# A change to a kernel

A Trainium2 kernel in raw Bass. Each change is traced through the code before it is run; then its result is given, and at the end why.

## The inputs

From the reference program:

~~~python
D_MODEL = 1024
BATCH = 1
SEQ = 512
DEPTH = 1
DEC_BATCH = 8
DEC_SEQ = 1
PAST_LEN = 4096
PAGE_SIZE = 128
D_A = D_MODEL
D_B = D_MODEL
GROUP = 128
CONV_A_W = 31
CONV_B_W = 3
CONV_F_W = 3
D_FF = 2816
D_IN = 2 * D_A + 3 * D_B + 2 * D_MODEL
RMS_EPS = 1e-6
LN_EPS = 1e-5
kernel_name = "hybrid_conformer_shortconv_convffn_step"
_drawn_inputs = setup_inputs
def setup_inputs(seed: int = 0) -> dict:
    key = jax.random.key(seed)
    ks = jax.random.split(key, 24)
    f32 = jnp.float32
    nrm = lambda k, shape, s: (jax.random.normal(k, shape, f32) * s)
    return {
        "x_prompt": nrm(ks[0], (BATCH, SEQ, D_MODEL), 1.0),
        "x_sample": nrm(ks[1], (DEC_BATCH, DEC_SEQ, D_MODEL), 1.0),
        "state_conv_a": nrm(ks[2], (DEPTH, DEC_BATCH, CONV_A_W - 1, D_A), 0.5),
        "state_conv_b": nrm(ks[3], (DEPTH, DEC_BATCH, CONV_B_W - 1, D_B), 0.5),
        "state_conv_ffn": nrm(ks[4], (DEPTH, DEC_BATCH, CONV_F_W - 1, D_FF), 1.0),
        "g_mix": 1.0 + nrm(ks[5], (DEPTH, D_MODEL), 0.02),
        "w_in": nrm(ks[6], (DEPTH, D_MODEL, D_IN), D_MODEL ** -0.5),
        "conv_a_w": nrm(ks[7], (DEPTH, CONV_A_W, D_A), CONV_A_W ** -0.5),
        "conv_a_b": nrm(ks[8], (DEPTH, D_A), 0.02),
        "ln_a_g": 1.0 + nrm(ks[9], (DEPTH, D_A), 0.02),
        "ln_a_b": nrm(ks[10], (DEPTH, D_A), 0.02),
        "w_a_out": nrm(ks[11], (DEPTH, D_A, D_MODEL), D_A ** -0.5),
        "conv_b_w": nrm(ks[12], (DEPTH, CONV_B_W, D_B), CONV_B_W ** -0.5),
        "w_b_out": nrm(ks[13], (DEPTH, D_B, D_MODEL), D_B ** -0.5),
        "w_o": nrm(ks[14], (DEPTH, D_MODEL, D_MODEL), D_MODEL ** -0.5),
        "g_ffn": 1.0 + nrm(ks[15], (DEPTH, D_MODEL), 0.02),
        "w_up": nrm(ks[16], (DEPTH, D_MODEL, 2 * D_FF), D_MODEL ** -0.5),
        "conv_f_w": nrm(ks[17], (DEPTH, CONV_F_W, D_FF), CONV_F_W ** -0.5),
        "w_down": nrm(ks[18], (DEPTH, D_FF, D_MODEL), D_FF ** -0.5),
        "g_final": 1.0 + nrm(ks[19], (D_MODEL,), 0.02),
    }
def setup_inputs(seed=0):
    import zlib
    import numpy as np
    out = dict(_drawn_inputs(seed))
    spreads = {}
    factors = {'conv_a_b': 4.754, 'ln_a_g': 7.707, 'ln_a_b': 8.0, 'g_ffn': 2.911, 'g_final': 2.836}
    for name, (base, spread) in spreads.items():
        noise = np.random.default_rng([zlib.crc32(name.encode()), seed]).standard_normal(out[name].shape)
        drawn = base * np.exp(spread * noise) if base else spread * noise
        out[name] = __import__('jax').numpy.asarray(drawn.astype(out[name].dtype))
    for name, factor in factors.items():
        out[name] = (out[name] * factor).astype(out[name].dtype)
    return out
~~~

## The kernel

This version passes the check below. Parts that the changes do not touch are left out, as marked.

~~~python
from contextlib import ExitStack
import concourse.bass as bass
from concourse import mybir
P = 128
ALU = mybir.AluOpType
ACT = mybir.ActivationFunctionType
F32 = mybir.dt.float32
F32R = mybir.dt.float32r
X = mybir.AxisListType.X
RMS_EPS = 1e-6
LN_EPS = 1e-5
RING = 4
POOL_TAPS = 10
DVE_TAPS = (15, 2, 4)
START = 1
def build(nc, x_prompt, x_sample, state_a, state_b, state_f, g_mix, w_in, conv_a_w, conv_a_b, ln_a_g, ln_a_b,
          w_a_out, conv_b_w, w_b_out, w_o, g_ffn, w_up, conv_f_w, w_down, g_final,
          y_prompt, y_sample, a_prompt, b_prompt, f_prompt, a_sample, b_sample, f_sample):
    _, SEQ, D = x_prompt.shape
    B = x_sample.shape[0]
    WA, WB = conv_a_w.shape[1], conv_b_w.shape[1]
    FF = w_down.shape[1]
    KT = D // P
    FT = FF // P
    N = SEQ + B
    H = N // 2
    PADA, PADB = WA - 1, WB - 1
    TT = SEQ // P
    POOL_N, DVE_N = POOL_TAPS, sum(DVE_TAPS)
    TAP_CUTS = [sum(DVE_TAPS[:j]) for j in range(len(DVE_TAPS) + 1)]
    MIX_N = DVE_TAPS[0]
    assert POOL_N + DVE_N == WA
    assert KT == 8 and FT == 22 and WB == 3 and N % 4 == 0 and H <= 512
    C_WA, C_BA, C_LG, C_LB, C_GF, C_WB = 0, WA, WA + 1, WA + 2, WA + 3, WA + 4
    C_SB = C_WB + WB
    NC = C_SB + B * PADB
    CF_W = B * PADB
    NCF = CF_W + WB
    G_MIX, G_B, G_BOUT, G_GATE, G_AOUT, G_O, G_UP = 0, 32, 40, 48, 64, 72, 80
    G_DOWN = G_UP + 2 * FT
    KSPLIT = (6, 6, 5, 5)
    KFIRST = (0, 6, 12, 17)
    S_Q, S_V, S_M, S_H, S_G = 0, 8, 16, 24, 32
    SQUARE_STEPS = {2 + j: (2 * j, 2 * j + 1) for j in range(KT // 2)}
    ROOT_STEP = KT - 1
    with ExitStack() as ctx:
        def sb(name, shape, dt=F32, stack=ctx):
            return stack.enter_context(nc.sbuf_tensor(name, shape, dt))
        def sem(name):
            return ctx.enter_context(nc.semaphore(name))
        ident = sb("ident", [P, P])
# ... lines 52 to 66 left out
        UW = PADA + N
# ... lines 68 to 70 left out
        FREE = KT * (3 * N + UW) - 2 * (FT - KT) * N
# ... lines 72 to 77 left out
        gf_row = sb("gf_row", [P, D], F32, final)
        sq_junk = sb("sq_junk", [P, D], F32, final)
# ... lines 80 to 86 left out
        psum = ctx.enter_context(nc.psum_tensor("psum", [P, 8, 512], F32))
        uf = u[:, :, :].rearrange("p t n -> p (t n)")
# ... lines 89 to 93 left out
        T_BANK = [4, 0, 2, 4, 2]
        TOK = [(TT, B)] + [(t, P) for t in range(TT)]
        crow = [ybf[:, j * P:(j + 1) * P] for j in range(4)]
        CROWS = [P, P, KT * (C_SB - C_LG), P]
# ... lines 98 to 101 left out
        u0 = KT * UW - FREE
        frow = [uf[:, j * P:(j + 1) * P] for j in range(4)]
        FS, FW = CF_W * FT, WB * FT
        FCUT = 3 * P - FS
        FROWS = [P, P, P, FW - FCUT]
        assert 2 * P < FS < 3 * P and FS + FW <= 512
        rinv = uf[:, u0:u0 + N]
        up_n = uf[:, u0 + N:u0 + 2 * N]
        cst_f = uf[:, u0 + 2 * N:u0 + 2 * N + FT * NCF].rearrange("p (t c) -> p t c", c=NCF)
        s2_at = u0 + 2 * N + FT * NCF
        ssum = uf[:, s2_at:s2_at + N]
        y_sq = ssum[:, 0:(TT + 1) * KT].rearrange("p (t n) -> p t n", n=KT)
        assert s2_at + N + P <= KT * UW and 4 * P <= u0
        tail_f = cst[:, :, :].rearrange("p t c -> p (t c)")[:, 0:(PADB + B) * FT].rearrange("p (r t) -> p r t", t=FT)
        t0, t1, t2 = (tmp[:, k, :] for k in range(3))
        h_tmp = [t0, t1, t2, cx[:, PADB:PADB + N]]
        win = t0[:, 0:B * WA].rearrange("p (b k) -> p b k", k=WA)
        win_w = t1[:, 0:B * WA].rearrange("p (b k) -> p b k", k=WA)
        SH = B * PADA // 2
        assert SH == PADA * KT // 2
# ... lines 122 to 125 left out
        SUM_SPLIT = [(mid[:, 14, :], mid[:, 15, :]), (mid[:, 12, :], mid[:, 13, :]), (act[:, 14, :], act[:, 15, :])]
# ... lines 127 to 139 left out
        hi_done, lo_done, mm_done, evicted = sem("hi_done"), sem("lo_done"), sem("mm_done"), sem("evicted")
# ... lines 141 to 148 left out
            sem(n) for n in ("sum_zero", "vsum_done", "mean_done", "frow_turned", "cst_f_done"))
        centred, squared, ssum_done, var_done, var_eps, var_root, rinv_done = (
            sem(n) for n in ("centred", "squared", "ssum_done", "var_done", "var_eps", "var_root", "rinv_done"))
        yb_gated, v_norm, v_sig, v_affine, table_set = (sem(n) for n in ("yb_gated", "v_norm", "v_sig", "v_affine", "table_set"))
        first_up, conv_f, fg_tail, silu_done = sem("first_up"), sem("conv_f"), sem("fg_tail"), sem("silu_done")
        f_turned, f_staged = sem("f_turned"), sem("f_staged")
        y_turned, y_scaled, y_squared, y_sq_set, y_sum, y_stat, y_root, y_inv, y_done = (
            sem(n) for n in ("y_turned", "y_scaled", "y_squared", "y_sq_set", "y_sum", "y_stat", "y_root", "y_inv", "y_done"))
        y_done_sc = sem("y_done_sc")
        last_part, last_out, last_turned = sem("last_part"), sem("last_out"), sem("last_turned")
        old_out, state_out = sem("old_out"), sem("state_out")
        y_out = sem("y_out")
        def out_of(t):
            return t + 3
        def merged(i):
            return i + 3
        def summed(i, k):
            return (POOL_N - 1) * i + k + POOL_N
        def halves(ap):
            return ap.rearrange("p (a b) -> p a b", a=2)
        def tile(t, i, lo=0, hi=None):
            hi = t.shape[2] if hi is None else hi
            return t[:, bass.ds(i, 1), lo:hi].rearrange("p o n -> p (o n)")
        def scal(t, i, c):
            return t[:, bass.ds(i, 1), c:c + 1].rearrange("p o c -> p (o c)")
        def acc(s):
            return psum[:, 2 * (s % 2):2 * (s % 2) + 2, 0:H]
# ... lines 176 to 178 left out
        LAST = [(N0, N), (0, N0)]
        LAST_TILES = [(2, 3, TT), (0, 1)]
        def last_acc(part):
            lo, hi = LAST[part]
            return psum[:, 2 + part, 0:hi - lo]
        def last_tile(t):
            return psum[0:P if t < TT else B, (4, 0, 6, 7, 5)[t], 0:P]
        def kview(w, rows=None):
            w = w[0] if rows is None else w[0, rows[0]:rows[1], :]
            return w.rearrange("(k p) n -> p k n", p=P)
        wi = kview(w_in)
        COL = {"a_val": 0, "a_gate": D, "b_B": 2 * D, "b_C": 3 * D, "b_x": 4 * D, "g_A": 5 * D, "g_B": 6 * D}
        block = ctx.enter_context(nc.Block())
        @block.sync
        def _(sp):
            sp.dma_start(x_tok[TT], x_sample.rearrange("b s d -> (b s) d")).then_inc(x_in[TT], 16)
            feature_rows = lambda ap: ap.rearrange("r (t c) -> (r t) c", c=P)
            for t in range(TT):
                sp.dma_start(x_tok[t], x_prompt[0, t * P:(t + 1) * P, :]).then_inc(x_in[t], 16)
            def load(g, s, src, k=KT):
                sp.wait_ge(lo_done, g - (RING - 1))
                sp.dma_start(raw[:, s, 0:k, :], src).then_inc(raw_in[s], 16)
            def pairs(first, names, w, it):
                for s in range(4):
                    c = names[s % 2] + (s // 2) * P + 2 * P * it
                    load(first + s, s, w[:, :, bass.ds(c, P)])
            for s in range(RING):
                c = (COL["a_val"], COL["a_gate"])[s % 2] + (s // 2) * P
                sp.dma_start(raw[:, s, :, :], wi[:, :, c:c + P]).then_inc(raw_in[s], 16)
                if s == 1:
                    taps_a = feature_rows(conv_a_w[0])
                    sp.dma_start(crow[0], taps_a[0:P, :]).then_inc(rows_in, 16)
                    sp.dma_start(crow[1][0:KT * WA - P, :], taps_a[P:KT * WA, :]).then_inc(rows_in, 16)
                    sp.dma_start(crow[1][KT * WA - P:P, :], feature_rows(conv_a_b)).then_inc(rows_in, 16)
                    for r, n, src in ((C_LG, 1, ln_a_g), (C_LB, 1, ln_a_b), (C_GF, 1, g_ffn), (C_WB, WB, conv_b_w[0])):
                        sp.dma_start(crow[2][KT * (r - C_LG):KT * (r - C_LG + n), :], feature_rows(src)).then_inc(rows_in, 16)
                    sp.dma_start(crow[3], feature_rows(state_b[0].rearrange("b k c -> (b k) c"))).then_inc(rows_in, 16)
            pairs(G_MIX + 4, (COL["b_C"], COL["b_x"]), wi, 0)
            with sp.Fori(1, KT // 2) as it:
                pairs(G_MIX + 8 * it, (COL["a_val"], COL["a_gate"]), wi, it)
                pairs(G_MIX + 8 * it + 4, (COL["b_C"], COL["b_x"]), wi, it)
            def plain(first, w, col):
                with sp.Fori(0, KT // RING) as it:
                    for s in range(RING):
                        load(first + RING * it + s, s, w[:, :, bass.ds(col + s * P + RING * P * it, P)])
            for old, new in ((state_a, a_sample), (state_b, b_sample), (state_f, f_sample)):
                k = old.shape[2]
                sp.dma_start(new[0, :, 0:k - 1, :], old[0, :, 1:k, :]).then_inc(old_out, 16)
            for i in range(2):
                src = state_a[0].rearrange("b k c -> (b k) c")[:, i * P:(i + 1) * P]
                sp.dma_start(st_row[i], src.rearrange("(h p) c -> p h c", h=2)).then_inc(state_in[i], 16)
            plain(G_B, wi, COL["b_B"])
            plain(G_BOUT, kview(w_b_out), 0)
            with sp.Fori(0, KT // 2) as it:
                pairs(G_GATE + 4 * it, (COL["g_A"], COL["g_B"]), wi, it)
            plain(G_AOUT, kview(w_a_out), 0)
            plain(G_O, kview(w_o), 0)
            wu = kview(w_up)
            with sp.Fori(0, FT // 2) as it:
                pairs(G_UP + 4 * it, (0, FF), wu, it)
            wd = kview(w_down)
            with sp.Fori(0, KT) as n:
                for s in range(RING):
                    load(G_DOWN + RING * n + s, s,
                         wd[:, KFIRST[s]:KFIRST[s] + KSPLIT[s], bass.ds(P * n, P)], KSPLIT[s])
            stores = [(2, 0, D), (3, 0, D)] + [(t, half * D // 2, (half + 1) * D // 2) for t in (0, 1) for half in range(2)]
            for j, (t, lo, hi) in enumerate(stores):
                sp.wait_ge(y_done, j + 1)
                sp.dma_start(y_prompt[0, t * P:(t + 1) * P, lo:hi], y[:, t, lo:hi]).then_inc(y_out, 16)
            sp.wait_ge(y_out, 16 * (len(stores) + 1))
            sp.wait_ge(old_out, 16 * 3)
            sp.wait_ge(state_out, 16 * 8)
        @block.gpsimd
        def _(pool):
            pool.sem_inc(pool_sum, summed(0, 0))
            pool.memset(ident[:, :], 0.0).then_inc(ident_set, 1)
            pool.wait_ge(ident_set, 1)
            pool.affine_select(out=ident[:, :], in_=ident[:, :], compare_op=ALU.not_equal, fill=1.0, base=0,
                               pattern=[[-1, P]], channel_multiplier=1).then_inc(ident_set, 1)
            pool.memset(u[:, :, 0:PADA], 0.0).then_inc(const_set, 1)
            pool.memset(cx[:, 0:PADB], 0.0).then_inc(const_set, 1)
            pool.wait_ge(const_set, 2)
            for k in range(1, KT, 2):
                pool.wait_ge(h_hi, k + 1)
                pool.tensor_tensor(act[:, 2 * k + 1, :], h_tmp[k % 4], act[:, 2 * k, :], ALU.subtract).then_inc(h_lo_odd, 1)
            for i in range(KT):
                part = gate_a[:, i, 0:SEQ]
                for k in range(1, POOL_N):
                    pool.wait_ge(prod_in, POOL_N * i + k + 1)
                    pool.wait_ge(pool_sum, summed(i, k - 1))
                    pool.tensor_tensor(part, part, prods[:, k - 1, :], ALU.add).then_inc(pool_sum, 1)
        @block.scalar
        def _(sc):
            for started in (tail_b_done, win_done, fg_tail, silu_done, y_squared):
                sc.sem_inc(started, START)
            def hi_split(g, s, k=KT, first=False):
                if first:
                    sc.wait_ge(raw_in[s], 16)
                else:
                    sc.wait_ge(raw_in[s], (g - s) * (16 // RING) + 16)
                    sc.wait_ge(mm_done, g - (RING - 1))
                sc.activation(w_hi[:, s, 0:k, :], raw[:, s, 0:k, :], ACT.Copy).then_inc(hi_done, 1)
            def evict(g, s, out, func):
                sc.wait_ge(mm_done, g + 1)
                sc.wait_ge(evicted, out_of(g - 1))
                sc.activation(halves(out), acc(s), func).then_inc(evicted, 1)
            def act_hi_split(out, src, sem_, value, scale=None):
                sc.wait_ge(sem_, value)
                if scale is None:
                    sc.activation(out, src, ACT.Copy).then_inc(act_hi, 1)
                else:
                    sc.activation(out, src, ACT.Copy, scale=scale).then_inc(act_hi, 1)
# ... lines 291 to 315 left out
            def products(i, first, last):
                for k in range(first, last):
                    if k == 0:
                        sc.wait_ge(u_done, START + i + 1)
                        out = tile(gate_a, i, 0, SEQ)
                    else:
                        sc.wait_ge(pool_sum, summed(i - 1, k))
                        out = prods[:, k - 1, :]
                    sc.activation(out, tile(u, i, k, k + SEQ), ACT.Copy, scale=scal(cst, i, C_WA + k)).then_inc(prod_in, 1)
# ... lines 325 to 343 left out
            def load_state(i):
                src = state_a[0].rearrange("b k c -> (b k) c")[:, i * P:(i + 1) * P]
                sc.dma_start(st_row[i % 2], src.rearrange("(h p) c -> p h c", h=2)).then_inc(state_in[i % 2], 16)
# ... lines 347 to 350 left out
            def state_tile(i):
                sc.wait_ge(state_turned, i + 1)
                if i + 2 < KT:
                    load_state(i + 2)
                if i > 0:
                    sc.wait_ge(win_conv, START + 3 * i)
                sc.activation(win[:, :, 0:PADA], psum[:, 4, 0:B * PADA].rearrange("p (b k) -> p b k", k=PADA),
                              ACT.Copy).then_inc(win_done, 1)
                sc.activation(win[:, :, PADA:WA].rearrange("p b k -> p (b k)"), tile(u, i, PADA + SEQ, UW),
                              ACT.Copy).then_inc(win_done, 1)
            def b_step(i, s):
                state_tile(i)
                sc.wait_ge(pool_sum, summed(KT - 1, POOL_N - 1))
                act_hi_split(tile(mid, 2 * i), t2, evicted, out_of(G_B + i))
                hi_split(G_B + RING + i, s)
# ... lines 366 to 390 left out
            def gate_step(it, s):
                g = G_GATE + RING * it + s
                i = 2 * it + s // 2
                if s % 2 == 0:
                    evict(g, s, tile(gate_a, i), ACT.Sigmoid)
                else:
                    sc.wait_ge(yb_gated, START + i)
                    evict(g, s, t1, ACT.Sigmoid)
                hi_split(g + RING, s)
            def square(t):
                sc.wait_ge(centred, t + 1)
                if t > 0:
                    sc.wait_ge(ssum_done, START + t)
                sc.activation(t0, v[:, t, :], ACT.Square).then_inc(squared, 1)
            def sum_hi_split(n, src, done, value):
                sc.wait_ge(done, value)
                sc.activation(SUM_SPLIT[n][0], src, ACT.Copy).then_inc(sum_hi, 1)
            def swish(t):
                sc.wait_ge(v_norm, t + 1)
                sc.wait_ge(prod_done, START + t)
                sc.activation(t0, v[:, t, :], ACT.Sigmoid, scale=cst[:, t, C_LG:C_LG + 1],
                              bias=cst[:, t, C_LB:C_LB + 1]).then_inc(v_sig, 1)
                sc.activation(v[:, t, :], v[:, t, :], ACT.Identity, scale=cst[:, t, C_LG:C_LG + 1],
                              bias=cst[:, t, C_LB:C_LB + 1]).then_inc(v_affine, 1)
# ... lines 415 to 465 left out
            def up_steps(it, first=False):
                for s in range(RING):
# ... lines 468 to 470 left out
                    if s % 2 == 0:
                        if first and s == 0:
                            sc.wait_ge(first_up, 1)
                        else:
                            sc.wait_ge(evicted, out_of(g))
                        sc.activation(tail_f[:, :, bass.ds(i, 1)].rearrange("p r o -> p (r o)"),
                                      cx[:, SEQ:SEQ + PADB + B], ACT.Copy).then_inc(fg_tail, 1)
                        sc.wait_ge(conv_f, START + 6 * i + 6)
                        sc.wait_ge(prod_done, START + 2 * KT + i)
                        sc.activation(t1, t0, ACT.Silu).then_inc(silu_done, 1)
                    else:
                        act_hi_split(tile(act, 2 * i), t2, prod_done, START + 2 * KT + i + 1)
            up_steps(0, first=True)
            with sc.Fori(1, FT // 2) as it:
                up_steps(it)
            sc.wait_ge(mm_done, G_DOWN)
            sc.dma_start(gf_row[:, :], g_final.rearrange("(o d) -> o d", o=1).broadcast_to([P, D])).then_inc(gf_in, 16)
            nf, hb = PADB * FT, B // 2
            sc.wait_ge(act_lo, START + S_G + FT)
            for j in range(3):
                sc.wait_ge(f_turned, j + 1)
# ... lines 492 to 494 left out
                if j == 0:
                    sc.dma_start(f_prompt[0, 0].rearrange("r (t c) -> (r t) c", c=P), f_stage[j][0:n, :]).then_inc(state_out, 16)
                else:
                    sc.dma_start(f_sample[0, (j - 1) * hb:j * hb, PADB - 1, :].rearrange("b (t c) -> b t c", c=P),
                                 f_stage[j][0:n, :]).then_inc(state_out, 16)
            sc.activation(rs, ms, ACT.Sqrt).then_inc(table_set, 1)
            def y_square(n, par):
                for t in range(TT + 1):
                    rows = P if t < TT else B
                    src = psum[:, 4 + 2 * par, t * P:(t + 1) * P] if t < TT else psum[0:B, 5 + 2 * par, 0:P]
                    sc.activation(sq_junk[0:rows, t * P:(t + 1) * P], src, ACT.Square,
                                  accum_out=y_sq[0:rows, t, bass.ds(n, 1)]).then_inc(y_squared, 1)
            def down_split(n, s):
                hi_split(G_DOWN + RING * n + RING + s, s, KSPLIT[s])
            sc.wait_ge(y_sq_set, 1)
            for s in range(RING):
                down_split(0, s)
            with sc.Fori(0, KT // 2 - 1) as it:
                for par in range(2):
                    n = 2 * it + par
                    down_split(n + 1, 0)
                    sc.wait_ge(y_scaled, START + 2 * n + 2)
                    sc.wait_ge(y_squared, START + (TT + 1) * n)
                    down_split(n + 1, 1)
                    y_square(n, par)
                    down_split(n + 1, 2)
                    down_split(n + 1, 3)
            sc.wait_ge(y_scaled, START + 2 * (KT - 2) + 2)
            sc.wait_ge(y_squared, START + (TT + 1) * (KT - 2))
            y_square(KT - 2, 0)
            sc.wait_ge(y_squared, START + (TT + 1) * (KT - 1))
            def last_square(n, t):
                rows = P if t < TT else B
                sc.wait_ge(last_turned, n)
                sc.activation(sq_junk[0:rows, t * P:(t + 1) * P], last_tile(t), ACT.Square,
                              accum_out=y_sq[0:rows, t, KT - 1:KT]).then_inc(y_squared, 1)
            def last_root(n, t):
                sc.wait_ge(y_squared, START + (TT + 1) * (KT - 1) + n)
                sc.activation(rs[:, t:t + 1], y_sq[:, t, KT - 1:KT], ACT.Sqrt, scale=1.0 / D,
                              bias=ms[:, t:t + 1]).then_inc(y_root, 1)
            for n, t in enumerate(LAST_TILES[0]):
                last_square(n + 1, t)
            sc.wait_ge(y_stat, 1)
            for n, t in enumerate(LAST_TILES[0]):
                last_root(n + 1, t)
            sc.wait_ge(y_inv, 1)
            sc.wait_ge(y_scaled, START + 2 * (KT - 1) + 3)
            sc.activation(y[0:B, TT, :], y[0:B, TT, :], ACT.Copy, scale=rs[0:B, TT:TT + 1]).then_inc(y_done_sc, 1)
            sc.wait_ge(y_done_sc, 1)
# ... lines 544 to 549 left out
        def _(ve):
# ... lines 551 to 555 left out
            def lo_split(g, s, k=KT, first=False):
                ve.wait_ge(hi_done, g + 1)
                if not first:
                    ve.wait_ge(mm_done, g - (RING - 1))
                ve.tensor_tensor(w_lo[:, s, 0:k, :], raw[:, s, 0:k, :], w_hi[:, s, 0:k, :], ALU.subtract).then_inc(lo_done, 1)
            def act_lo_split(out, src, hi, a):
                ve.wait_ge(act_hi, a + 1)
                ve.tensor_tensor(out, src, hi, ALU.subtract).then_inc(act_lo, 1)
            def out_of_psum(g, t):
                ve.wait_ge(mm_done, g + 1)
                ve.wait_ge(evicted, out_of(t - 1))
            def copy_xT(j):
                t, n = TOK[j]
                ve.wait_ge(x_turned, j + 1)
                pair = T_BANK[t]
                ve.tensor_scalar(xT[:, :, t * P:t * P + n].rearrange("p (b k) n -> p b k n", b=2),
                                 psum[:, pair:pair + 2, :].rearrange("p b (k n) -> p b k n", k=4)[:, :, :, 0:n],
                                 1.0, None, ALU.mult).then_inc(xT_done, 1)
# ... lines 574 to 587 left out
            def copy_xT_half(t):
                ve.wait_ge(x_turned, t + 2)
                ve.tensor_scalar(xT[:, KT // 2:KT, t * P:(t + 1) * P], psum[:, T_BANK[t] + 1, :].rearrange("p (k n) -> p k n", k=4),
                                 1.0, None, ALU.mult).then_inc(xT_done, 1)
# ... lines 592 to 644 left out
            def narrow(i, out_main, out_side, w, w_c, state, s_c, done):
                for k in range(WB):
                    wk = scal(w, i, w_c + k)
                    side = cx[:, PADB + SEQ:PADB + N] if k == PADB else \
                        state[:, bass.ds(i, 1), s_c + k:s_c + B * PADB:PADB].rearrange("p o b -> p (o b)")
                    for j, (out, src) in enumerate(((out_main, cx[:, k:k + SEQ]), (out_side, side))):
                        if k == 0:
                            ve.tensor_scalar(out, src, wk, None, ALU.mult).then_inc(done, 1)
                        else:
                            ve.wait_ge(done, START + 6 * i + 2 * k + j - 1)
                            ve.scalar_tensor_tensor(out=out, in0=src, scalar=wk, in1=out, op0=ALU.mult,
                                                    op1=ALU.add).then_inc(done, 1)
# ... lines 657 to 721 left out
            def gate_step(it, s):
                g = G_GATE + RING * it + s
                if s % 2 == 1:
                    i = 2 * it + s // 2
                    ve.wait_ge(evicted, out_of(g))
                    ve.tensor_tensor(tile(y_b, i), tile(y_b, i), t1, ALU.mult).then_inc(yb_gated, 1)
                lo_split(g + RING, s)
            def square_sum(t, at):
                ve.wait_ge(squared, at + t + 1)
                ve.wait_ge(ssum_done, START + at + t)
                ve.tensor_tensor(ssum, ssum, t0, ALU.add).then_inc(ssum_done, 1)
            def sum_lo_split(n, src):
                ve.wait_ge(sum_hi, n + 1)
                ve.tensor_tensor(SUM_SPLIT[n][1], src, SUM_SPLIT[n][0], ALU.subtract).then_inc(sum_lo, 1)
            def root(n, eps):
                ve.wait_ge(var_done, n)
                ve.tensor_scalar(halves(rinv), stat_banks, eps, None, ALU.add).then_inc(var_eps, 1)
                ve.wait_ge(var_root, n)
                ve.reciprocal(rinv, rinv).then_inc(rinv_done, 1)
                ve.wait_ge(rinv_done, n)
# ... lines 742 to 800 left out
            def up_steps(it, first=False):
                for s in range(RING):
                    g = G_UP + RING * it + s
                    i = 2 * it + s // 2
                    if first and s == 0:
                        ve.wait_ge(evicted, out_of(g))
                        ve.tensor_tensor(cx[:, PADB:PADB + N], cx[:, PADB:PADB + N], rinv, ALU.mult).then_inc(first_up, 1)
                        out_of_psum(g + 1, g + 1)
                        ve.tensor_tensor(halves(up_n), acc(s + 1), halves(rinv), ALU.mult).then_inc(evicted, 1)
                        ve.wait_ge(first_up, 1)
                        narrow(i, t0[:, 0:SEQ], t0[:, SEQ:N], cst_f, CF_W, cst_f, 0, conv_f)
# ... lines 812 to 815 left out
                    if s % 2 == 0:
                        ve.wait_ge(fg_tail, START + i)
                        ve.wait_ge(conv_f, START + 6 * i)
                        ve.wait_ge(silu_done, START + i)
                        ve.tensor_tensor(halves(cx[:, PADB:PADB + N]), acc(s), halves(rinv), ALU.mult).then_inc(evicted, 1)
                        ve.wait_ge(evicted, out_of(g))
                        narrow(i, t0[:, 0:SEQ], t0[:, SEQ:N], cst_f, CF_W, cst_f, 0, conv_f)
                        lo_split(g + RING, s)
                    else:
                        if not first or s != 1:
                            ve.tensor_tensor(halves(up_n), acc(s), halves(rinv), ALU.mult).then_inc(evicted, 1)
                        ve.wait_ge(evicted, out_of(g))
                        ve.wait_ge(silu_done, START + i + 1)
                        ve.wait_ge(act_lo, START + S_G + i)
                        ve.tensor_tensor(t2, up_n, t1, ALU.mult).then_inc(prod_done, 1)
                        lo_split(g + RING, s)
                        act_lo_split(tile(act, 2 * i + 1), t2, tile(act, 2 * i), S_G + i)
            up_steps(0, first=True)
            with ve.Fori(1, FT // 2) as it:
                up_steps(it)
            def down_split(n, s):
                lo_split(G_DOWN + RING * n + RING + s, s, KSPLIT[s])
            def down_out(n, par):
                ve.wait_ge(mm_done, G_DOWN + RING * n + RING)
                ve.wait_ge(evicted, out_of(G_DOWN + n - 1))
                ve.wait_ge(y_turned, START + n)
                ve.tensor_tensor(halves((t0, t1)[par]), acc(par), halves(tile(xT, n)), ALU.add).then_inc(evicted, 1)
            def y_scale(n, par):
                ve.wait_ge(y_turned, START + n + 1)
                at = bass.ds(P * n, P)
                ve.tensor_tensor(y[:, 0:TT, at], psum[:, 4 + 2 * par, :].rearrange("p (t c) -> p t c", c=P),
                                 gf_row[:, at].rearrange("p (o c) -> p o c", o=1).broadcast_to([P, TT, P]),
                                 ALU.mult).then_inc(y_scaled, 1)
                ve.tensor_tensor(y[0:B, TT, at], psum[0:B, 5 + 2 * par, 0:P], gf_row[0:B, at], ALU.mult).then_inc(y_scaled, 1)
            ve.memset(y_sq, 1.0).then_inc(y_sq_set, 1)
            for s in range(RING - 1):
                down_split(0, s)
            down_out(0, 0)
            down_split(0, RING - 1)
            ve.wait_ge(gf_in, 16)
            with ve.Fori(0, KT // 2 - 1) as it:
                for par in range(2):
                    n = 2 * it + par
                    down_split(n + 1, 0)
                    y_scale(n, par)
                    down_split(n + 1, 1)
                    down_split(n + 1, 2)
                    down_out(n + 1, 1 - par)
                    down_split(n + 1, 3)
            y_scale(KT - 2, 0)
            def last_out_of(part, lo, hi):
                at = LAST[part][0]
                ve.wait_ge(last_part, part + 1)
                ve.tensor_tensor(t1[:, lo:hi], last_acc(part)[:, lo - at:hi - at], xT[:, KT - 1, lo:hi], ALU.add).then_inc(last_out, 1)
            def last_scale(t, n):
                rows = P if t < TT else B
                ve.wait_ge(y_squared, START + (TT + 1) * (KT - 1) + n)
                ve.tensor_tensor(y[0:rows, t, D - P:D], last_tile(t), gf_row[0:rows, D - P:D], ALU.mult).then_inc(y_scaled, 1)
            def last_root(n, roots, lo, hi):
                ve.wait_ge(y_root, roots)
                ve.reciprocal(rs[:, lo:hi], rs[:, lo:hi]).then_inc(y_inv, 1)
                ve.wait_ge(y_inv, n)
            def last_y(t, cols):
                ve.tensor_scalar(y[:, t, cols], y[:, t, cols], rs[:, t:t + 1], None, ALU.mult).then_inc(y_done, 1)
            last_out_of(0, N0, N)
            ve.wait_ge(y_squared, START + (TT + 1) * (KT - 1))
            ve.tensor_reduce(stat[:, 18:18 + TT + 1], y_sq[:, :, 0:KT - 1], X, ALU.add).then_inc(y_sum, 1)
            ve.wait_ge(y_sum, 1)
            ve.tensor_scalar(ms, stat[:, 18:18 + TT + 1], 1.0 / D, RMS_EPS, ALU.mult, ALU.add).then_inc(y_stat, 1)
            for n, t in enumerate(LAST_TILES[0]):
                last_scale(t, n + 1)
            last_root(1, 3, 2, TT + 1)
            ve.wait_ge(y_scaled, START + 2 * (KT - 1) + 3)
            for t in (2, 3):
                last_y(t, slice(0, D))
# ... lines 891 to 894 left out
            last_root(2, 5, 0, 2)
            ve.wait_ge(y_scaled, START + 2 * (KT - 1) + 5)
            for t in LAST_TILES[1]:
                for half in range(2):
                    last_y(t, slice(half * D // 2, (half + 1) * D // 2))
        @block.tensor
        def _(pe):
            pe.sem_inc(y_turned, START)
            def spread_rms(j):
                t, n = TOK[j]
                pe.wait_ge(diag_done, j + 1)
                pe.matmul(rms_inv[:, t * P:t * P + n], unit_row[0:n, :], diag[t][0:n, 0:n], start=True, stop=True).then_inc(rms_spread, 1)
            pe.wait_ge(ident_set, 2)
            pe.wait_ge(unit_set, 1)
            def warm(n, bank):
                for _ in range(n):
                    pe.transpose(psum[:, bank, 2 * P:3 * P], ident[:, :], ident[:, :])
            warm(8, 7)
            for j, (t, n) in enumerate(TOK):
# ... lines 914 to 921 left out
                if j == 0:
                    pe.wait_ge(gm_in, 16)
                    pe.transpose(psum[:, 6, 0:KT], gm_row, ident[0:KT, 0:KT]).then_inc(gm_turned, 1)
            pe.wait_ge(gm_set, 1)
            for j in range(TT):
# ... lines 927 to 931 left out
            def hi_pass(s, rhs, a, j, k, start):
                for part in range(2):
                    for h in range(2):
                        pe.matmul(a[:, h, :], w_hi[:, s, j, :], rhs[:, 2 * k + part, h * H:(h + 1) * H],
                                  start=start and part == 0, stop=False)
            def lo_pass(s, rhs, a, j, k, stop):
                for h in range(2):
                    last = pe.matmul(a[:, h, :], w_lo[:, s, j, :], rhs[:, 2 * k, h * H:(h + 1) * H], start=False, stop=stop)
                return last
            def unit(g, s, rhs, t=None, dst=None, ks=range(KT), first=True, final=True, done=None,
                     midway=None, early=None):
                t = g if t is None else t
                dst = s if dst is None else dst
                if first:
                    pe.wait_ge(evicted, out_of(t - 2))
                pe.wait_ge(hi_done, g + 1)
                a = psum[:, 2 * (dst % 2):2 * (dst % 2) + 2, 0:H]
                end = len(ks) - 1
                for j, k in enumerate(ks):
                    if j == end:
                        pe.wait_ge(lo_done, g + 1)
                        for jj in range(end):
                            lo_pass(s, rhs, a, jj, ks[jj], False)
                        if midway is not None:
                            midway()
                    if j == 2 and early is not None:
                        early()
                    if done is not None:
                        pe.wait_ge(*done(k))
                    hi_pass(s, rhs, a, j, k, first and j == 0)
                lo_pass(s, rhs, a, end, ks[end], final).then_inc(mm_done, 1)
# ... lines 963 to 984 left out
            def mean_over_features(n):
                pe.wait_ge(ones_set, 1)
                pe.wait_ge(sum_lo, n + 1)
                for part in range(2):
                    for h in range(2):
                        last = pe.matmul(psum[:, 6 + h, 0:H], ones_r, SUM_SPLIT[n][part][:, h * H:(h + 1) * H],
                                         start=part == 0, stop=part == 1)
                return last
            def tiles_from(a):
                return lambda k: (act_lo, START + a + 1 + k)
# ... lines 995 to 1000 left out
            def b_unit(i, s):
                unit(G_B + i, s, act)
                pe.wait_ge(state_in[i % 2], 16 * (i // 2) + 16)
                pe.wait_ge(win_done, START + 2 * i)
                for h in range(2):
                    last = pe.transpose(psum[:, 4, h * SH:(h + 1) * SH], st_row[i % 2][:, h, :], ident[0:SH, 0:SH])
                last.then_inc(state_turned, 1)
# ... lines 1008 to 1020 left out
            def mean():
                mean_over_features(0).then_inc(mean_done, 1)
            def variance():
                pe.wait_ge(centred, KT)
                mean_over_features(1).then_inc(var_done, 1)
# ... lines 1026 to 1040 left out
            def mean_square():
                mean_over_features(2).then_inc(var_done, 1)
            for s in range(RING):
                unit(G_UP + s, s, mid, done=tiles_from(S_H), early=mean_square if s == 1 else None)
            with pe.Fori(1, FT // 2) as it:
                for s in range(RING):
                    unit(G_UP + RING * it + s, s, mid)
            pe.wait_ge(fg_tail, START + FT)
            pe.wait_ge(cst_f_done, 1)
            nf, hb = PADB * FT, B // 2 * FT
            tail = cst[:, :, :].rearrange("p t c -> p (t c)")
            for j, (c, n) in enumerate(((0, nf), (nf, hb), (nf + hb, hb))):
                if j == 2:
                    pe.wait_ge(var_eps, 2)
                pe.transpose(psum[0:n, 4 + j, 0:P], tail[:, c:c + n], ident[:, :]).then_inc(f_turned, 1)
            def turn(n, par):
                pe.wait_ge(evicted, out_of(G_DOWN + n))
                src = (t0, t1)[par]
                for t in range(TT):
                    pe.transpose(psum[:, 4 + 2 * par, t * P:(t + 1) * P], src[:, t * P:(t + 1) * P], ident[:, :])
                pe.transpose(psum[0:B, 5 + 2 * par, 0:P], src[:, SEQ:N], ident[:, :]).then_inc(y_turned, 1)
            def down(n, par, turned=None):
                for s in range(RING):
                    unit(G_DOWN + RING * n + s, s, act, t=G_DOWN + n, dst=par,
                         ks=range(KFIRST[s], KFIRST[s] + KSPLIT[s]), first=s == 0, final=s == RING - 1,
                         done=tiles_from(S_G))
                    if s == 0 and turned is not None:
                        turn(turned, 1 - par)
            down(0, 0)
            pe.wait_ge(f_staged, 3)
            with pe.Fori(0, KT // 2 - 1) as it:
                for par in range(2):
                    pe.wait_ge(y_scaled, START + 4 * it)
                    pe.wait_ge(y_squared, START + 2 * (TT + 1) * it)
                    down(2 * it + 1 + par, 1 - par, 2 * it + par)
            pe.wait_ge(y_scaled, START + 2 * (KT - 3))
            pe.wait_ge(y_squared, START + (TT + 1) * (KT - 3))
            def turn_last(tiles):
                for t in tiles:
                    lo, hi = t * P, min((t + 1) * P, N)
                    pe.transpose(last_tile(t), t1[:, lo:hi], ident[:, :]).then_inc(last_turned, 1)
            pe.wait_ge(evicted, out_of(G_DOWN + KT - 3))
            for part, (lo, hi) in enumerate(LAST):
                for s in range(RING):
                    g = G_DOWN + RING * (KT - 1) + s
                    pe.wait_ge(hi_done, g + 1)
                    for j in range(KSPLIT[s]):
                        k = KFIRST[s] + j
                        for x in range(2):
                            pe.matmul(last_acc(part), w_hi[:, s, j, :], act[:, 2 * k + x, lo:hi],
                                      start=s == 0 and j == 0 and x == 0, stop=False)
                    if s == 0 and part == 0:
                        turn(KT - 2, 0)
                    if s == 0 and part == 1:
                        pe.wait_ge(y_scaled, START + 2 * (KT - 1))
                        pe.wait_ge(y_squared, START + (TT + 1) * (KT - 1))
                        pe.wait_ge(last_out, 1)
                        turn_last(LAST_TILES[0])
                    pe.wait_ge(lo_done, g + 1)
                    for j in range(KSPLIT[s]):
                        last = pe.matmul(last_acc(part), w_lo[:, s, j, :], act[:, 2 * (KFIRST[s] + j), lo:hi], start=False,
                                         stop=s == RING - 1 and j == KSPLIT[s] - 1)
# ... lines 1103 to 1106 left out
_INS = ['x_prompt', 'x_sample', 'state_conv_a', 'state_conv_b', 'state_conv_ffn', 'g_mix', 'w_in', 'conv_a_w',
        'conv_a_b', 'ln_a_g', 'ln_a_b', 'w_a_out', 'conv_b_w', 'w_b_out', 'w_o', 'g_ffn', 'w_up', 'conv_f_w',
        'w_down', 'g_final']
def kernel(**inputs):
# ... lines 1111 to 1116 left out
    for name in _INS:
        a = np.ascontiguousarray(inputs[name])
        arrays[f"in_{name}"] = a
        args.append(nc.dram_tensor(f"in_{name}", a.shape, mb.dt.from_np(a.dtype), kind="ExternalInput").ap())
# ... lines 1121 to 1126 left out
    for i, shape in enumerate(outs):
        args.append(nc.dram_tensor(f"out_{i}", shape, mb.dt.float32, kind="ExternalOutput").ap())
# ... lines 1129 to 1132 left out
~~~

## The check

Each version is built for the chip and then run in the instruction-level simulator with its race detector on. The run must end, and the outputs must be finite and agree with the reference within bounds. A version can fail by a data race, a semaphore race, a deadlock, NaN or inf, wrong values, a read of memory that it has not written, or a refusal by the build. The simulator fills memory that was never written with NaN and refuses most reads of bytes that still belong to an earlier tile.

## Change 1, to the kernel above

~~~diff
--- before.py
+++ after.py
@@ -112,6 +112,10 @@
         ssum = uf[:, s2_at:s2_at + N]
         y_sq = ssum[:, 0:(TT + 1) * KT].rearrange("p (t n) -> p t n", n=KT)
         assert s2_at + N + P <= KT * UW and 4 * P <= u0
+        Q = 32
+        BLOCKS = P // Q * P + Q
+        y_blocks = [uf[:, u0 + par * BLOCKS:u0 + (par + 1) * BLOCKS] for par in range(2)]
+        assert SEQ == P // Q * P and B <= Q and 2 * BLOCKS <= 2 * N + FT * NCF
         tail_f = cst[:, :, :].rearrange("p t c -> p (t c)")[:, 0:(PADB + B) * FT].rearrange("p (r t) -> p r t", t=FT)
         t0, t1, t2 = (tmp[:, k, :] for k in range(3))
         h_tmp = [t0, t1, t2, cx[:, PADB:PADB + N]]
@@ -152,12 +156,14 @@
         yb_gated, v_norm, v_sig, v_affine, table_set = (sem(n) for n in ("yb_gated", "v_norm", "v_sig", "v_affine", "table_set"))
         first_up, conv_f, fg_tail, silu_done = sem("first_up"), sem("conv_f"), sem("fg_tail"), sem("silu_done")
         f_turned, f_staged = sem("f_turned"), sem("f_staged")
-        y_turned, y_scaled, y_squared, y_sq_set, y_sum, y_stat, y_root, y_inv, y_done = (
-            sem(n) for n in ("y_turned", "y_scaled", "y_squared", "y_sq_set", "y_sum", "y_stat", "y_root", "y_inv", "y_done"))
+        y_blocked, y_moved = sem("y_blocked"), sem("y_moved")
+        y_scaled, y_squared, y_sq_set, y_sum, y_stat, y_root, y_inv, y_done = (
+            sem(n) for n in ("y_scaled", "y_squared", "y_sq_set", "y_sum", "y_stat", "y_root", "y_inv", "y_done"))
         y_done_sc = sem("y_done_sc")
         last_part, last_out, last_turned = sem("last_part"), sem("last_out"), sem("last_turned")
         old_out, state_out = sem("old_out"), sem("state_out")
         y_out = sem("y_out")
+        MOVES = 16 * 2 * P // Q
         def out_of(t):
             return t + 3
         def merged(i):
@@ -237,10 +243,24 @@
             with sp.Fori(0, FT // 2) as it:
                 pairs(G_UP + 4 * it, (0, FF), wu, it)
             wd = kview(w_down)
-            with sp.Fori(0, KT) as n:
+            def load_down(n):
                 for s in range(RING):
                     load(G_DOWN + RING * n + s, s,
                          wd[:, KFIRST[s]:KFIRST[s] + KSPLIT[s], bass.ds(P * n, P)], KSPLIT[s])
+            def move_y(n, par):
+                sp.wait_ge(y_blocked, 2 * n + 2)
+                for a in range(P // Q):
+                    at = bass.ds(P * n + Q * a, Q)
+                    sp.dma_start(y[:, 0:TT, at], y_blocks[par][Q * a:Q * (a + 1), 0:SEQ].rearrange("r (j t c) -> r j t c", t=TT, c=Q)
+                                 .rearrange("r j t c -> r (j t) c")).then_inc(y_moved, 16)
+                    sp.dma_start(y[0:B, TT, at], y_blocks[par][Q * (a + 1) - B:Q * (a + 1), SEQ:SEQ + Q]).then_inc(y_moved, 16)
+            for n in range(2):
+                load_down(n)
+            with sp.Fori(1, KT // 2) as it:
+                for par in range(2):
+                    load_down(2 * it + par)
+                    move_y(2 * it - 2 + par, par)
+            move_y(KT - 2, 0)
             stores = [(2, 0, D), (3, 0, D)] + [(t, half * D // 2, (half + 1) * D // 2) for t in (0, 1) for half in range(2)]
             for j, (t, lo, hi) in enumerate(stores):
                 sp.wait_ge(y_done, j + 1)
@@ -498,11 +518,11 @@
                     sc.dma_start(f_sample[0, (j - 1) * hb:j * hb, PADB - 1, :].rearrange("b (t c) -> b t c", c=P),
                                  f_stage[j][0:n, :]).then_inc(state_out, 16)
             sc.activation(rs, ms, ACT.Sqrt).then_inc(table_set, 1)
-            def y_square(n, par):
+            def y_square(n):
+                sc.wait_ge(y_moved, MOVES * (n + 1))
                 for t in range(TT + 1):
                     rows = P if t < TT else B
-                    src = psum[:, 4 + 2 * par, t * P:(t + 1) * P] if t < TT else psum[0:B, 5 + 2 * par, 0:P]
-                    sc.activation(sq_junk[0:rows, t * P:(t + 1) * P], src, ACT.Square,
+                    sc.activation(sq_junk[0:rows, t * P:(t + 1) * P], y[0:rows, t, bass.ds(P * n, P)], ACT.Square,
                                   accum_out=y_sq[0:rows, t, bass.ds(n, 1)]).then_inc(y_squared, 1)
             def down_split(n, s):
                 hi_split(G_DOWN + RING * n + RING + s, s, KSPLIT[s])
@@ -512,16 +532,13 @@
             with sc.Fori(0, KT // 2 - 1) as it:
                 for par in range(2):
                     n = 2 * it + par
-                    down_split(n + 1, 0)
-                    sc.wait_ge(y_scaled, START + 2 * n + 2)
+                    for s in range(RING - 1):
+                        down_split(n + 1, s)
                     sc.wait_ge(y_squared, START + (TT + 1) * n)
-                    down_split(n + 1, 1)
-                    y_square(n, par)
-                    down_split(n + 1, 2)
-                    down_split(n + 1, 3)
-            sc.wait_ge(y_scaled, START + 2 * (KT - 2) + 2)
+                    y_square(n)
+                    down_split(n + 1, RING - 1)
             sc.wait_ge(y_squared, START + (TT + 1) * (KT - 2))
-            y_square(KT - 2, 0)
+            y_square(KT - 2)
             sc.wait_ge(y_squared, START + (TT + 1) * (KT - 1))
             def last_square(n, t):
                 rows = P if t < TT else B
@@ -838,31 +855,37 @@
             def down_out(n, par):
                 ve.wait_ge(mm_done, G_DOWN + RING * n + RING)
                 ve.wait_ge(evicted, out_of(G_DOWN + n - 1))
-                ve.wait_ge(y_turned, START + n)
                 ve.tensor_tensor(halves((t0, t1)[par]), acc(par), halves(tile(xT, n)), ALU.add).then_inc(evicted, 1)
-            def y_scale(n, par):
-                ve.wait_ge(y_turned, START + n + 1)
+                ve.wait_ge(evicted, out_of(G_DOWN + n))
+            def y_block(par):
+                src = (t0, t1)[par]
+                ve.transpose(y_blocks[par][:, 0:SEQ], src[:, 0:SEQ].rearrange("p (t r j) -> p j t r", t=TT, j=P // Q)).then_inc(y_blocked, 1)
+                ve.transpose(y_blocks[par][:, SEQ:SEQ + Q], src[:, N - Q:N]).then_inc(y_blocked, 1)
+            def y_scale(n):
+                ve.wait_ge(y_squared, START + (TT + 1) * (n + 1))
                 at = bass.ds(P * n, P)
-                ve.tensor_tensor(y[:, 0:TT, at], psum[:, 4 + 2 * par, :].rearrange("p (t c) -> p t c", c=P),
+                ve.tensor_tensor(y[:, 0:TT, at], y[:, 0:TT, at],
                                  gf_row[:, at].rearrange("p (o c) -> p o c", o=1).broadcast_to([P, TT, P]),
                                  ALU.mult).then_inc(y_scaled, 1)
-                ve.tensor_tensor(y[0:B, TT, at], psum[0:B, 5 + 2 * par, 0:P], gf_row[0:B, at], ALU.mult).then_inc(y_scaled, 1)
+                ve.tensor_tensor(y[0:B, TT, at], y[0:B, TT, at], gf_row[0:B, at], ALU.mult).then_inc(y_scaled, 1)
             ve.memset(y_sq, 1.0).then_inc(y_sq_set, 1)
             for s in range(RING - 1):
                 down_split(0, s)
             down_out(0, 0)
+            y_block(0)
             down_split(0, RING - 1)
             ve.wait_ge(gf_in, 16)
             with ve.Fori(0, KT // 2 - 1) as it:
                 for par in range(2):
                     n = 2 * it + par
-                    down_split(n + 1, 0)
-                    y_scale(n, par)
-                    down_split(n + 1, 1)
-                    down_split(n + 1, 2)
+                    for s in range(RING - 1):
+                        down_split(n + 1, s)
                     down_out(n + 1, 1 - par)
-                    down_split(n + 1, 3)
-            y_scale(KT - 2, 0)
+                    ve.wait_ge(y_squared, START + (TT + 1) * n)
+                    y_block(1 - par)
+                    down_split(n + 1, RING - 1)
+                    y_scale(n)
+            y_scale(KT - 2)
             def last_out_of(part, lo, hi):
                 at = LAST[part][0]
                 ve.wait_ge(last_part, part + 1)
@@ -899,7 +922,6 @@
                     last_y(t, slice(half * D // 2, (half + 1) * D // 2))
         @block.tensor
         def _(pe):
-            pe.sem_inc(y_turned, START)
             def spread_rms(j):
                 t, n = TOK[j]
                 pe.wait_ge(diag_done, j + 1)
@@ -1053,28 +1075,16 @@
                 if j == 2:
                     pe.wait_ge(var_eps, 2)
                 pe.transpose(psum[0:n, 4 + j, 0:P], tail[:, c:c + n], ident[:, :]).then_inc(f_turned, 1)
-            def turn(n, par):
-                pe.wait_ge(evicted, out_of(G_DOWN + n))
-                src = (t0, t1)[par]
-                for t in range(TT):
-                    pe.transpose(psum[:, 4 + 2 * par, t * P:(t + 1) * P], src[:, t * P:(t + 1) * P], ident[:, :])
-                pe.transpose(psum[0:B, 5 + 2 * par, 0:P], src[:, SEQ:N], ident[:, :]).then_inc(y_turned, 1)
-            def down(n, par, turned=None):
+            def down(n, par):
                 for s in range(RING):
                     unit(G_DOWN + RING * n + s, s, act, t=G_DOWN + n, dst=par,
                          ks=range(KFIRST[s], KFIRST[s] + KSPLIT[s]), first=s == 0, final=s == RING - 1,
                          done=tiles_from(S_G))
-                    if s == 0 and turned is not None:
-                        turn(turned, 1 - par)
             down(0, 0)
             pe.wait_ge(f_staged, 3)
             with pe.Fori(0, KT // 2 - 1) as it:
                 for par in range(2):
-                    pe.wait_ge(y_scaled, START + 4 * it)
-                    pe.wait_ge(y_squared, START + 2 * (TT + 1) * it)
-                    down(2 * it + 1 + par, 1 - par, 2 * it + par)
-            pe.wait_ge(y_scaled, START + 2 * (KT - 3))
-            pe.wait_ge(y_squared, START + (TT + 1) * (KT - 3))
+                    down(2 * it + 1 + par, 1 - par)
             def turn_last(tiles):
                 for t in tiles:
                     lo, hi = t * P, min((t + 1) * P, N)
@@ -1089,11 +1099,8 @@
                         for x in range(2):
                             pe.matmul(last_acc(part), w_hi[:, s, j, :], act[:, 2 * k + x, lo:hi],
                                       start=s == 0 and j == 0 and x == 0, stop=False)
-                    if s == 0 and part == 0:
-                        turn(KT - 2, 0)
                     if s == 0 and part == 1:
-                        pe.wait_ge(y_scaled, START + 2 * (KT - 1))
-                        pe.wait_ge(y_squared, START + (TT + 1) * (KT - 1))
+                        pe.wait_ge(evicted, out_of(G_DOWN + KT - 2))
                         pe.wait_ge(last_out, 1)
                         turn_last(LAST_TILES[0])
                     pe.wait_ge(lo_done, g + 1)
~~~

### Trace

1. Hunks in order.
- Views: `y_blocks[0..1]` of `BLOCKS` columns each, over `uf` from `u0`.
- Semaphores: `y_turned` goes, `y_blocked` and `y_moved` come, `MOVES` = 16·2·128/32 = 128.
- SP: `load_down(n)` and `move_y(n, par)`, which issues eight DMAs per n from `y_blocks` to `y`, each adding 16 to `y_moved`.
- ScalarE: `y_square(n)` reads `y` in SBUF after `y_moved`, and the split order changes.
- VectorE: `down_out` gains a wait on its own eviction, `y_block` is new, and `y_scale` works in place on `y` after `y_squared`.
- TensorE: `turn` goes with its waits on `y_scaled` and `y_squared`. The last product now waits for `evicted` of G_DOWN+6.

2. Does the space hold? N = 520, UW = 550, FREE = 8·(1560+550) − 2·14·520 = 2320, so u0 = 4400 − 2320 = 2080. BLOCKS = 4·128+32 = 544, and 1088 ≤ 1040 + 22·19 = 1458. The blocks end at column 3168, below `ssum` at 3538. No allocation is added.

3. What do the blocks overwrite? Block 0 covers `rinv` and 24 columns of `up_n`. Block 1 covers the rest of `up_n` and 48 columns of `cst_f`. Their printed readers are the VectorE ops of `up_steps`. `y_block(0)` follows `ve.wait_ge(mm_done, G_DOWN + RING * n + RING)`, and those matmuls wait on `act_lo` of every tile through `tiles_from(S_G)`. `act_lo` follows `prod_done` and, through `silu_done`, `conv_f`. These reads are complete. The locations of `f_stage` and `y` are left out.

4. Does the index map come out right? The input view "p (t r j) -> p j t r" has j = 4, t = 4, r = 32. VectorE transposes separate 32×32 blocks, as the Trainium skill's VectorE page states, so block row 32a+r, columns (j, t, c), holds src[32a+c, 128t+4r+j]. The DMA source walks r, (j t), c. The destination walks partition p = 4r+j, then t, then c, which is the same order with 16384 elements on each side. The dims are grouped differently, as with the `f_sample` store of [b, t, c] from [n, P]. Both sides take partitions from dim 0. Sample b is column 512+b, which is row 24+b of the block starting at 488, and the slice `Q * (a + 1) - B:Q * (a + 1)` picks it. The values agree.

5. Are the operands legal? The transpose is fp32, SBUF to SBUF, with both sizes multiples of 32. Its input has three free dims and its output one. The Trainium skill does not say whether the builder wants equal shapes here, so a modest build risk stays.

6. Are the buffers reused safely? In trip n, `y_block` for n+1 writes the block that move n−1 read. It follows `ve.wait_ge(y_squared, START + (TT + 1) * n)`, meaning squares 0..n−1 are done, and square n−1 waited for move n−1. For t0/t1, `down_out(n+2)` follows `y_scale(n)`, which waits for square n, hence for move n and for `y_blocked`. That holds if the count on `y_moved` is unambiguous.

7. Does a cycle of waits arise? Trip n=0: SP issues `load_down(2)`, whose s=3 needs the lo split of unit (1,3), `down_split(0, 3)`, placed after `y_block(0)`. Then `move_y(0)` finds `y_blocked` = 2. ScalarE does splits of (2,0..2), then square 0, then (2,3). VectorE's `y_block` for 1 needs no square when n=0. For middle n, `load_down(n+2)` needs hi split (n+1,3), behind square n−1, whose move was issued earlier. The last trip and `move_y(6)` have the same shape. No cycle appears.

8. Can `sc.wait_ge(y_moved, MOVES * (n + 1))` be met by the next move's increments? All moves share one semaphore. The Trainium skill's DMA page warns that two in-flight DMAs on one semaphore let a later one's early engine completions fill an earlier one's count, and that completion is not FIFO per issuing engine. So move n+1 must not be issued before move n has landed. Its own wait is `y_blocked` ≥ 2n+4, met by `y_block` for n+1, which waits only for squares 0..n−1. That wait alone does not order it after move n.

9. Does a load between them order it? For n=0: SP does `move_y(0)`, `load_down(3)`, `move_y(1)`. `load_down(3)` at s=3 waits for `lo_done` ≥ G_DOWN+12, the lo split of unit (2,3), which is `down_split(1, 3)`. That needs the hi split of the same unit, which ScalarE issues after square 0 and its wait for `y_moved` ≥ 128. Thus move 1 is issued after move 0 was seen complete. For n=4: `load_down(7)` at s=3 needs the split of unit (6,3), behind square 4 and `y_moved` ≥ 640. Moves 0 through 5 are thus mutually ordered.

10. What about the last pair? At it=3, par=1, SP does `load_down(7)`, then `move_y(5, 1)`. The loop ends and `move_y(KT - 2, 0)` follows with no load between. Its only wait is `y_blocked` ≥ 14. VectorE trip n=5 runs splits (7,0..2), `down_out(6)`, the wait `y_squared` ≥ 1+25 (squares 0..4), and then `y_block(0)` for 6. The splits need `raw_in`, ScalarE's hi splits (7,0..2) and earlier matmuls. ScalarE issues those three before `y_square(5)`. `down_out(6)` needs matmuls through (6,3), whose hi split stands after square 4. Nothing in this chain waits for move 5.

11. So at the end, `y_blocked` can reach 14 with move 5 in flight, and SP then queues the eight DMAs of move 6. ScalarE's square 5 waits for `y_moved` ≥ 768. Move 5 carries it from 640 to 768, but move 6 adds to the same semaphore with nothing between. Sixteen early increments of move 6 can replace sixteen missing from move 5. The wait has two possible sets of increments. Behind it, square 5 could read columns of `y` not yet landed.

12. Other places: last banks are `last_acc` 2 and 3, after the eviction of n=5. Tiles 2, 3 and TT use banks 6, 7, 5, freed from y turning. Bank 0 for tile 1 comes after the eviction of n=6. `last_out_of` writes t1 after `y_scale(6)`. These close. `y_scale` in place follows its squares and precedes the final stores through `y_scaled` waits.

13. Weighing: the certain fault in program order is the missing order between moves 5 and 6 on `y_moved`. The dependent read of `y` is its consequence, but the ambiguous wait comes first, since a detector judging increments finds it whatever the timing. Ahead of it stands only the transpose's shape handling at build. The forecast is a semaphore race on `y_moved` at the end of the down projection.

Verdict before the run: it fails with a semaphore race (chance of passing: 13 in 100).

### Result

The version failed with a semaphore race.

~~~text
SemaphoreRace: SP (I-625) increments semaphore 186:y_moved from 768 to 784 and is not ordered after Activation (I-9336)'s wait for it >= 768, which can be met by SP (I-572) (incremented it to 656), SP (I-579) (incremented it to 672), SP (I-586) (incremented it to 688), SP (I-593) (incremented it to 704), SP (I-600) (incremented it to 720), SP (I-607) (incremented it to 736), SP (I-614) (incremented it to 752), SP (I-621) (incremented it to 768) and also by SP (I-579) (incremented it to 672), SP (I-586) (incremented it to 688), SP (I-593) (incremented it to 704), SP (I-600) (incremented it to 720), SP (I-607) (incremented it to 736), SP (I-614) (incremented it to 752), SP (I-621) (incremented it to 768) and this update: on hardware the wait may pass after either.
~~~

## Trying a fix

Steps 10 and 11 found this fault: SP (I-625), from `move_y(KT - 2, 0)`, takes `y_moved` from 768 to 784, unordered with the Activation (I-9336) wait for 768 in `y_square(5)`. SP must see 768 before move 6; step 9 already orders moves 0 through 5.

~~~diff
--- before.py
+++ after.py
@@ -261,4 +261,5 @@
                     load_down(2 * it + par)
                     move_y(2 * it - 2 + par, par)
+            sp.wait_ge(y_moved, MOVES * (KT - 2))
             move_y(KT - 2, 0)
             stores = [(2, 0, D), (3, 0, D)] + [(t, half * D // 2, (half + 1) * D // 2) for t in (0, 1) for half in range(2)]
~~~

128·6 is 768, exactly the total of moves 0 through 5, so every increment of move 6 comes after those that square 5 counts. The new wait needs only DMAs already issued, so it closes no cycle. The next total, 896, has no later increments. The remaining risk is a second fault in the last squares, scales or turns, which the stopped run never reached; the printed waits there appear to close. Chance of passing: 85 in 100.

The patched version passed the check.

The run confirms that the added wait closes the race on `y_moved` and deadlocks nowhere in the check; the patched version was not run on a chip. It cures the fault and gives up only the overlap of moves 5 and 6. "SP must see 768 before move 6" is too strong: a semaphore for each `par` would also separate the two moves. No other printed pair of moves lacks the order.

## Why change 1 failed

The rule is in the message and in the Trainium skill's DMA page: DMAs in flight on one semaphore can fill each other's counts. Before the change TensorE's `turn` did this work, and `y_turned` rose by one engine's instructions in their order, with no DMA in it. By that page a chip could square and scale parts of `y` not yet landed (not run).

The trace in hindsight. Steps 9 and 10 decide the case and hold: step 9 limits the fault to the last pair, and its last `load_down(7)` needs `lo_done` ≥ G_DOWN+28, behind square 4. The build doubt of step 5 is settled: the build took the `ve.transpose` operands, and the patched version keeps them. The layout of step 4 is borne out by the patched version's right values, with the move's source unchanged. The list of printed readers in step 3 is not complete: `ve.reciprocal(rinv, rinv)` in `root` also reads `rinv`, on the same engine, and this does not change the outcome. Step 3 left `f_stage` and `y` open because their lines are left out; the patched version meets no fault there in the simulator.

To carry over. When DMAs of successive loop trips share one semaphore, check each wait, the peeled last trip above all, for what keeps the next trip's DMA from being issued before that wait's count has landed. An order that rests on a load between two moves ends where the loads end.
